# A change to a kernel

A Trainium2 kernel in raw Bass. Each change is traced through the code before it is run; then its result is given, and at the end why.

## The inputs

From the reference program:

~~~python
D_MODEL = 1024
BATCH = 1
SEQ = 512
DEPTH = 2
GRID_W = 64
CTX_LEN = 256
N_EVEN = (DEPTH + 1) // 2
N_ODD = DEPTH // 2
FOURIER_GROUPS = 4
FOURIER_DIM = 128
FOURIER_WIDTH = FOURIER_GROUPS * FOURIER_DIM
NA_HEADS = 8
NA_HEAD_DIM = 64
NA_WIDTH = NA_HEADS * NA_HEAD_DIM
NA_KH_MAX = 8
NA_KW = 16
AB_IN = FOURIER_WIDTH + 3 * NA_WIDTH
AB_OUT = FOURIER_WIDTH + NA_WIDTH
DIFF_HEADS = 8
DIFF_HEAD_DIM = 64
DIFF_V_DIM = 2 * DIFF_HEAD_DIM
DIFF_QK_WIDTH = DIFF_HEADS * 2 * DIFF_HEAD_DIM
DIFF_V_WIDTH = DIFF_HEADS * DIFF_V_DIM
ROPE_THETA = 10000.0
Q_BLOCK = 128
MLP_HIDDEN = 4 * D_MODEL
NORM_EPS = 1e-6
SUBLN_EPS = 1e-5
NEG_INF = -1e30
kernel_name = 'hybrid_fourier_natten_diffattn_dit'
_drawn_inputs = setup_inputs
def setup_inputs(seed: int = 0) -> dict:
    key = jax.random.key(seed)
    ks = jax.random.split(key, 22)
    D = D_MODEL
    def nrm(k, shape, scale):
        return jax.random.normal(k, shape, jnp.float32) * scale
    return {
        'x': nrm(ks[0], (BATCH, SEQ, D), 1.0),
        'c': nrm(ks[1], (BATCH, D), 1.0),
        'ctx': nrm(ks[2], (BATCH, CTX_LEN, D), 1.0),
        'c_ctx': nrm(ks[3], (D,), 1.0),
        'w_mod': nrm(ks[4], (DEPTH, D, 6 * D), 0.5 * D ** -0.5),
        'b_mod': nrm(ks[5], (DEPTH, 6 * D), 0.02),
        'norm_mix_g': 1.0 + nrm(ks[6], (DEPTH, D), 0.02),
        'norm_mlp_g': 1.0 + nrm(ks[7], (DEPTH, D), 0.02),
        'w_mlp_in': nrm(ks[8], (DEPTH, D, MLP_HIDDEN), D ** -0.5),
        'w_mlp_out': nrm(ks[9], (DEPTH, MLP_HIDDEN, D), MLP_HIDDEN ** -0.5),
        'w_in_ab': nrm(ks[10], (N_EVEN, D, AB_IN), D ** -0.5),
        'w_out_ab': nrm(ks[11], (N_EVEN, AB_OUT, D), AB_OUT ** -0.5),
        'na_rpb': nrm(ks[12], (N_EVEN, NA_HEADS, 2 * NA_KH_MAX - 1, 2 * NA_KW - 1), 0.1),
        'w_qkv_diff': nrm(ks[13], (N_ODD, D, 2 * DIFF_QK_WIDTH + DIFF_V_WIDTH), D ** -0.5),
        'w_out_diff': nrm(ks[14], (N_ODD, DIFF_V_WIDTH, D), DIFF_V_WIDTH ** -0.5),
        'diff_lq1': nrm(ks[15], (N_ODD, DIFF_HEAD_DIM), 0.1),
        'diff_lk1': nrm(ks[16], (N_ODD, DIFF_HEAD_DIM), 0.1),
        'diff_lq2': nrm(ks[17], (N_ODD, DIFF_HEAD_DIM), 0.1),
        'diff_lk2': nrm(ks[18], (N_ODD, DIFF_HEAD_DIM), 0.1),
        'diff_subln_g': 1.0 + nrm(ks[19], (N_ODD, DIFF_V_DIM), 0.02),
        'final_norm_g': 1.0 + nrm(ks[20], (D,), 0.02),
    }
def setup_inputs(seed=0):
    import zlib
    import numpy as np
    out = dict(_drawn_inputs(seed))
    spreads = {}
    factors = {'norm_mix_g': 8.0,
     'norm_mlp_g': 4.524,
     'na_rpb': 8.0,
     'diff_lq1': 6.785,
     'diff_lk1': 8.0,
     'diff_lq2': 7.208,
     'diff_lk2': 200.0,
     'diff_subln_g': 200.0,
     'final_norm_g': 25.963}
    for name, (base, spread) in spreads.items():
        noise = np.random.default_rng([zlib.crc32(name.encode()), seed]).standard_normal(out[name].shape)
        drawn = base * np.exp(spread * noise) if base else spread * noise
        out[name] = jnp.asarray(drawn.astype(out[name].dtype))
    for name, factor in factors.items():
        out[name] = (out[name] * factor).astype(out[name].dtype)
    return out
~~~

## The kernel

This version passes the check below. Parts that the changes do not touch are left out, as marked.

~~~python
from contextlib import ExitStack, contextmanager
import numpy as np
import concourse.bass as bass
from concourse import mybir
F32 = mybir.dt.float32
F32R = mybir.dt.float32r
ALU = mybir.AluOpType
ACT = mybir.ActivationFunctionType
AX = mybir.AxisListType
P = 128
D = 1024
KT = D // P
LAT, CTX = 512, 256
TOK = LAT + CTX
NT = TOK // P
# ... lines 16 to 40 left out
NTILES = HPAIRS * NT
class Steps:
    def __init__(self, eng, sem):
        self.eng, self.sem, self.n = eng, sem, 0
    def wait(self, ins):
        ins.then_inc(self.sem, 1)
        self.n = self.n + 1
        self.eng.wait_ge(self.sem, self.n)
# ... lines 49 to 55 left out
def build(nc, t):
    ctx = ExitStack()
    with ctx:
        base = 16512
        def at(name, shape, dt, offset):
            return nc.alloc_sbuf_tensor_at(name, shape, dt, offset=offset)
        size = lambda *shape: int(np.prod(shape)) * 4
# ... lines 63 to 70 left out
        scr = rest + 2 * size(TOK, KT)
# ... lines 72 to 74 left out
        h_hi, h_lo = h[:, :, 0], h[:, :, 1]
        raw = at("raw", [P, SLOTS, 1024], F32, raw_at)
        w_hi = at("w_hi", [P, SLOTS, 1024], F32R, whi_at)
        w_lo = at("w_lo", [P, SLOTS, 1024], F32R, wlo_at)
        c_off = [con_at]
        def const(name, shape, dt=F32):
            o = c_off[0]
            c_off[0] += (size(*shape[1:]) + 31) // 32 * 32
            assert c_off[0] <= rest
            return at(name, shape, dt, o)
        ident = const("ident", [P, P])
        ones_r = const("ones", [P, P], F32R)
        mods = const("mods", [P, 24, 2, 4])
        b_mod = const("b_mod_sb", [P, 24, 4])
        gains = const("gains", [P, 5, KT])
        gs = const("gs", [P, 4, 2, KT])
# ... lines 91 to 97 stand in the diff
        dft_lo = const("dft_lo", [P, 256], F32R)
        lam_in = const("lam_in", [HD, 4])
        lam_t = const("lam_t", [P, 8])
        subg = const("subg", [P, 2])
        ctmp = at("ctmp", [P, KT, 2], F32, mod_at)
        mod_ring = at("mod_ring", [P, RING, 512], F32, mod_at)
        mod_acc = at("mod_acc", [P, 2, 512], F32, mod_at + size(RING, 512))
        acc_lo = at("acc_lo", [P, 2, 512], F32R, mod_at + size(RING, 512))
        acc_hi = at("acc_hi", [P, 2, 512], F32R, mod_at + size(RING + 2, 512))
        cact_wide = at("cact_wide", [P, KT, 32], F32, mod_at + size(2, 512))
        big = at("mod_big", [P, 3, KT, 512], F32, rest)
        mod_late = at("mod_late", [P, KT, 512], F32, scr)
        mod_w = [big[:, i] for i in range(3)] + [mod_late[:]]
        early_acc = [at(f"early_acc{i}", [P, 2, 512], F32, rest + size(8 + i, TOK) + size(i, 256)) for i in range(2)]
        early_lo = [at(f"early_lo{i}", [P, 2, 512], F32R, rest + size(8 + i, TOK) + size(i, 256)) for i in range(2)]
        hid_hi = at("hid_hi", [P, KT, TOK], F32R, rest)
        hid_lo = at("hid_lo", [P, KT, TOK], F32R, rest + size(KT, TOK))
        out_t = at("out_t", [P, KT, LAT], F32, raw_at)
        rows_last = at("rows_last", [P, 256], F32, a_at)
        x_gain = at("x_gain", [P, 3, 256], F32, a_at + size(256))
# ... lines 118 to 124 stand in the diff
        f_hi = at("f_hi", [P, 4, TOK], F32R, rest)
        f_lo = at("f_lo", [P, 4, TOK], F32R, rest + size(4, TOK))
        y_hi, y_lo = f_hi, f_lo
        u_at = rest + 2 * size(4, TOK)
        u_hi = at("u_hi", [P, NT, 4, 256], F32R, u_at)
        u_lo = at("u_lo", [P, NT, 4, 256], F32R, u_at + size(NT, 4, 256))
        u_sum = at("u_sum", [P, NT, 4, 256], F32, u_at + size(NT, 4, 256))
        dft_raw = at("dft_raw", [P, 256], F32, mod_at)
        assert u_at + 2 * size(NT, 4, 256) <= mod_at + size(RING, 512)
        v0 = at("v0", [P, NT, 512], F32, u_at)
        v0s = at("v0s", [P, 3, 512], F32, u_at + size(NT, 512))
        pr_at = u_at + size(NT + 3, 512)
        prob0 = at("prob0", [P, 4, 512], F32, pr_at)
        pt0 = at("pt0", [P, 4, 512], F32, pr_at + size(4, 512))
        bias_at = pr_at + size(8, 512) + size(256)
# ... lines 140 to 145 left out
        bias_hi = [[at(f"bias_hi{i}{v}", [P, 256], F32R,
                       dft_at + i * size(256) if v == 2 else hi_at + size(2 * i + v, 256)) for v in range(3)]
# ... lines 148 to 164 left out
        v1 = at("v1", [P, NT, D], F32, rest + size(HEADS, LAT + TOK))
        cs_at = rest + size(HEADS, LAT + TOK) + size(NT, D)
# ... lines 167 to 175 left out
        aturn = [at(f"aturn{p}", [P, NT, 256], F32, turn_at + p * size(NT, 256)) for p in range(2)]
        o_raw = at("o_raw", [P, HEADS, LAT], F32, turn_at + 2 * size(NT, 256))
        assert turn_at + 2 * size(NT, 256) + size(HEADS, LAT) <= raw_at
# ... lines 179 to 195 left out
        ps = ctx.enter_context(nc.psum_tensor("ps", [P, 8, 512], F32))
        ones = ones_r[:].bitcast(F32)
        def sem(name):
            return ctx.enter_context(nc.semaphore(name))
# ... lines 200 to 215 left out
        group_ok = sem("group_ok")
        half_summed = sem("half_summed")
        half_out = sem("half_out")
        half_turned = sem("half_turned")
        ones_ok = sem("ones_ok")
        lam_mm = sem("lam_mm")
        lam_exp = sem("lam_exp")
        lam_ok = sem("lam_ok")
        relu_made = sem("relu_made")
        relu_used = sem("relu_used")
        hid_made = sem("hid_made")
        x_added = sem("x_added")
        first_done = sem("first_done")
        first_added = sem("first_added")
        sq_made = sem("sq_made")
# ... lines 231 to 237 stand in the diff
        h_made = sem("h_made")
        out_made = sem("out_made")
        out_pool = sem("out_pool")
        gain_made = sem("gain_made")
        rows_copied = sem("rows_copied")
        out_stored = sem("out_stored")
        dsteps = sem("dsteps")
        f_hi_s = sem("f_hi_s")
        f_out = sem("f_out")
        qk_out = sem("qk_out")
        dft_hi_s = sem("dft_hi_s")
        dft_lo_s = sem("dft_lo_s")
        u_mm = sem("u_mm")
        u_hi_s = sem("u_hi_s")
        u_copy_s = sem("u_copy_s")
# ... lines 253 to 291 left out
        c1 = sem("c1")
# ... lines 293 to 332 left out
        def span(g):
            return 512 if g % NT < 4 else 256
# ... lines 335 to 352 left out
        def f_parts(i):
            for bank, c0, n in both if i < 3 else even:
                lat = max(0, min(LAT, c0 + n) - c0)
                if lat:
                    yield bank, 0, lat, (lambda buf, c0=c0, n=lat: buf[:, i, 0:LAT].rearrange(
                        "p (s q r) -> p q s r", s=2, r=4)[:, c0 // ROWS:(c0 + n) // ROWS])
                if lat < n:
                    yield bank, lat, n - lat, lambda buf, c0=c0 + lat, n=n - lat: buf[:, i, c0:c0 + n]
        def f_ps(i, bank, c0, n):
            src = ps[:, 2 * f_pair(i) + bank, c0:c0 + n]
            return src.rearrange("p (q s r) -> p q s r", s=2, r=4) if bank == 0 or c0 == 0 and i == 3 else src
# ... lines 364 to 384 left out
        def width(s):
            return s.stop - s.start
# ... lines 387 to 392 left out
        def _(sp):
# ... lines 394 to 401 left out
            for dst, name in ((ident, "ident"), (lam_in, "lam"), (b_mod, "b_mod"), (gains, "gains"), (mask, "mask"),
# ... lines 403 to 473 left out
            sp.wait_ge(norm_rows, 6)
# ... lines 475 to 499 left out
        def _(pool):
            def low(u, s, pieces=1):
                pool.wait_ge(hi_made, u + 1)
                for p in range(pieces):
                    sl = slice(p * (1024 // pieces), (p + 1) * (1024 // pieces))
                    ins = nc.gpsimd.tensor_tensor(w_lo[:, s, sl], raw[:, s, sl], w_hi[:, s, sl].bitcast(F32),
                                                  op=ALU.subtract)
# ... lines 507 to 510 left out
            def norm(i, nxt):
                if i:
                    low(nxt + AHEAD, (nxt + AHEAD) % SLOTS, 4)
                tok = part(i, 1)[3]
                for k in range(KT):
# ... lines 516 to 520 left out
                    nc.gpsimd.tensor_tensor(h_lo[:, k, tok], tmp_b[:, k % 2, tok], h_hi[:, k, tok].bitcast(F32),
                                            op=ALU.subtract).then_inc(h_made, 1)
# ... lines 523 to 534 left out
            def bias_masked(hp):
                pool.wait_ge(bias_in[hp % 2], 32 * (hp // 2 + 1))
                for i in range(2):
                    bv = bias[:, hp % 2, i].rearrange("p v (c r) -> p v c r", r=ROWS)
                    for v in range(3):
                        ins = nc.gpsimd.tensor_tensor(bv[:, v], mask[:, v].unsqueeze(2).broadcast_to([P, 32, ROWS]),
                                                      bv[:, v], op=ALU.subtract)
                ins.then_inc(bias_ok, 1)
                pool.wait_ge(bias_ok, hp + 1)
            def bias_low(hp, v):
                for i in range(2):
                    pool.wait_ge(bh_made, 6 * hp + 2 * v + i + 1)
                    nc.gpsimd.tensor_tensor(bias_lo[:, hp % 2, i, v], bias[:, hp % 2, i, v], bias_hi[i][v][:].bitcast(F32),
                                            op=ALU.subtract).then_inc(bl_made, 1)
            def heads_low(hp):
# ... lines 550 to 552 left out
                nc.gpsimd.tensor_tensor(q_lo[hp][:], q0[:, hp], q_hi[hp][:].bitcast(F32), op=ALU.subtract).then_inc(ql_made, 1)
                pool.wait_ge(kh_made, hp + 1)
                nc.gpsimd.tensor_tensor(k_lo[hp][:], k0[:, hp], k_hi[hp][:].bitcast(F32), op=ALU.subtract).then_inc(kl_made, 1)
            def out_low(j):
                hp, sl = j // 3, slice(256 * (j % 3), 256 * (j % 3) + 256)
                pool.wait_ge(oh_made, j + 1)
                nc.gpsimd.tensor_tensor(o0_lo[:, hp, sl], o0_raw[j % 2][:], o0_hi[:, hp, sl].bitcast(F32),
                                        op=ALU.subtract).then_inc(ol_made, 1)
# ... lines 561 to 595 left out
            def keys_low1(h):
                pool.wait_ge(kh1, h + 1)
                for sl in (slice(0, 384), slice(384, TOK)):
                    ins = nc.gpsimd.tensor_tensor(akl[h % 2][:, sl], k1[:, h, sl], akh[h % 2][:, sl].bitcast(F32),
                                                  op=ALU.subtract)
                ins.then_inc(kl1, 1)
            def queries_low1(h):
                pool.wait_ge(qh1, h + 1)
                for sl in (slice(0, 256), slice(256, LAT)):
                    ins = nc.gpsimd.tensor_tensor(aql[h % 2][:, sl], q1[:, h, sl], aqh[h % 2][:, sl].bitcast(F32),
                                                  op=ALU.subtract)
                ins.then_inc(ql1, 1)
            def out_square(m):
                pool.wait_ge(o1, m + 1)
                sl = slice(256 * (m % 2), 256 * (m % 2) + 256)
                ins = nc.gpsimd.tensor_tensor(osq[m // 2][:, sl], o_raw[:, m // 2, sl], o_raw[:, m // 2, sl], op=ALU.mult)
# ... lines 612 to 635 left out
            for k in range(5, KT):
                pool.wait_ge(gain_made, k - 4)
                nc.gpsimd.tensor_tensor(out_t[:, k, 256:LAT], x_gain[:, k - 5], rows_last[:], op=ALU.mult).then_inc(out_pool, 1)
        @block.scalar
        def _(act):
# ... lines 641 to 659 left out
            def squares_part(i, m, j):
                x, _, cols, tok = part(i, j)
# ... lines 662 to 669 left out
                nc.scalar.activation(tmp_b[:, m % 2, tok], x[:, m, cols], ACT.Square).then_inc(sqp_made[j], 1)
            def norm_root(i, j):
                c = slice(part(i, j)[3].start // P, part(i, j)[3].stop // P)
                act.wait_ge(norm_sum, 2 * i + j + 1)
                nc.scalar.activation(stat[:, 40 + c.start:40 + c.stop], ps[:, 6 + j, 0:width(c)],
                                     ACT.Sqrt, bias=eps_c[:, 0:1], scale=1.0 / D).then_inc(norm_sqrt, 1)
            def h_high(i, j, k):
                _, v, _, tok = part(i, j)
# ... lines 678 to 681 left out
                if j:
                    if k >= 2:
                        act.wait_ge(h_made, step(i, 1, k - 2) + 1)
                    nc.scalar.activation(tmp_b[:, k % 2, tok], tmp_a[:, k % 2, tok], ACT.Identity, bias=shift)
                nc.scalar.activation(h_hi[:, k, tok], tmp_a[:, k % 2, tok], ACT.Identity, bias=shift).then_inc(hh_made, 1)
# ... lines 687 to 709 left out
            def last_tail():
# ... lines 711 to 719 left out
                act.wait_ge(norm_rows, 10)
                nc.scalar.activation(rows_last[:], ps[:, 7, 0:256], ACT.Copy).then_inc(rows_copied, 1)
            def mlp(layer):
                u0 = FIRST[f"mlp{layer}"]
                def blk(b, first, last):
                    for i in range(12 if last else 16):
# ... lines 726 to 728 left out
                        if i < 8:
# ... lines 730 to 734 left out
                            for bank, c0, n in chunks:
                                ins = nc.scalar.activation(tmp_a[:, i % 2, c0:c0 + n],
# ... lines 737 to 768 left out
            nc.scalar.activation(stat[:, 63:64], eps_c[:, 0:1], ACT.Sqrt)
# ... lines 770 to 787 left out
            for i in range(4):
# ... lines 789 to 792 left out
                for bank, c0, n, cols in f_parts(i):
                    ins = nc.scalar.activation(cols(f_hi), f_ps(i, bank, c0, n), ACT.Copy)
# ... lines 795 to 799 left out
            for name, dst, scale in (("q0", q0, -1.0 / 8), ("k0", k0, 1.0)):
                for i in range(4):
# ... lines 802 to 804 left out
                    for bank, c0, n in even:
                        ins = nc.scalar.activation(dst[:, i, c0:c0 + n], ps[:, 2 * (u % 2) + bank, 0:n],
# ... lines 807 to 851 left out
            def exps0(g, i):
# ... lines 853 to 856 left out
                nc.scalar.activation(prob0[:, c, 0:w], ps[:, c, 0:w], ACT.Exp, scale=-1.0, bias=stat[:, c:c + 1],
                                     accum_out=stat[:, 4 + c:5 + c]).then_inc(e_made, 1)
# ... lines 859 to 868 left out
            nc.scalar.activation(ident_r[:], ident[:], ACT.Copy).then_inc(ident_ok, 1)
# ... lines 870 to 875 left out
            nc.scalar.activation(stat[:, 62:63], eps_c[:, 0:1], ACT.Exp)
            act.wait_ge(unit_done, FIRST["out0"])
            for n in range(NT):
                nc.scalar.activation(v0[:, n], ps[:, V0_BANK[n]], ACT.Copy).then_inc(v0_out, 1)
            for g in range(NTILES + 5):
                hp, t_ = g // NT, g % NT
# ... lines 882 to 897 left out
            nc.scalar.activation(stat[:, 63:64], eps_c[:, 0:1], ACT.Sqrt)
# ... lines 899 to 914 left out
            for j in range(2):
                for i in range(4 - j):
                    high_u(FIRST["v1"] + 4 * j + i + AHEAD)
                if j == 0:
                    act.wait_ge(rope_done, 1)
                    act.wait_ge(unit_done, FIRST["v1"] + 4)
                    for n in range(NT):
                        nc.scalar.activation(v1[:, n, 0:512], ps[:, V1_BANK[0][n]], ACT.Copy).then_inc(v1_out, 1)
            nc.scalar.activation(stat[:, 62:63], eps_c[:, 0:1], ACT.Exp)
# ... lines 924 to 927 left out
            for n in range(0, NT, 2):
# ... lines 929 to 941 left out
            def exps(n, i):
# ... lines 943 to 946 left out
                total = stat[:, 22 + n % 3:23 + n % 3] if i else l_first[:, n:n + 1]
                nc.scalar.activation(aprob[:, n % 3, i], scores_ps(n)[:, TOK * i:TOK * i + TOK], ACT.Exp, scale=-1.0,
                                     bias=stat[:, c:c + 1], accum_out=total).then_inc(e1, 1)
# ... lines 950 to 964 left out
            nc.scalar.activation(stat[:, 63:64], eps_c[:, 0:1], ACT.Sqrt)
# ... lines 966 to 989 left out
        def _(dve):
            st = Steps(dve, dsteps)
            V = nc.vector
            tt = V.tensor_tensor
            def mod_step(k, target, vs):
                dve.wait_ge(mod_in[k % RING], target)
                w = mod_ring[:, k % RING]
                for v in range(vs):
                    if k == 0:
                        ins = V.tensor_scalar(mod_acc[:, v], w, cact[:, 0, v:v + 1], None, ALU.mult)
                    else:
                        dve.wait_ge(dsteps, st.n + 1 - vs)
                        ins = V.scalar_tensor_tensor(out=mod_acc[:, v], in0=w, scalar=cact[:, k, v:v + 1],
                                                     in1=mod_acc[:, v], op0=ALU.mult, op1=ALU.add)
                    ins.then_inc(dsteps, 1)
                    st.n = st.n + 1
                dve.wait_ge(dsteps, st.n)
                dve.sem_inc(mod_used, 1)
                if k == KT - 1:
                    st.wait(V.tensor_copy(acc_hi[:, 0:vs], mod_acc[:, 0:vs]))
                    tt(acc_lo[:, 0:vs], mod_acc[:, 0:vs], acc_hi[:, 0:vs].bitcast(F32), op=ALU.subtract).then_inc(mod_summed, 1)
            def early_steps(m, ks):
                acc = early_acc[m % 2]
                for k in ks:
                    dve.wait_ge(big_in[2][k // 4], mod_slot(m)[1])
                    for v in range(2):
                        if k == 0:
                            ins = V.tensor_scalar(acc[:, v], mod_w[2][:, k], cact[:, 0, v:v + 1], None, ALU.mult)
                        else:
                            dve.wait_ge(dsteps, st.n - 1)
                            ins = V.scalar_tensor_tensor(out=acc[:, v], in0=mod_w[2][:, k], scalar=cact[:, k, v:v + 1],
                                                         in1=acc[:, v], op0=ALU.mult, op1=ALU.add)
                        ins.then_inc(dsteps, 1)
                        st.n = st.n + 1
                    if k % 4 == 3:
                        dve.wait_ge(dsteps, st.n)
                        dve.sem_inc(early_used, 1)
            def early_split(m):
                st.wait(V.tensor_copy(acc_hi[:], early_acc[m % 2][:]))
                tt(early_lo[m % 2][:], early_acc[m % 2][:], acc_hi[:].bitcast(F32), op=ALU.subtract).then_inc(mod_summed, 1)
            def extract(b, j, vs, m=None):
# ... lines 1031 to 1037 left out
                idb = ident[:].unsqueeze(1).broadcast_to([P, 4, P])
                acc = buf[:].rearrange("p v (c q) -> p v c q", c=4)
                for v in range(vs):
                    ins = tt(acc[:, v], ps[:, bank + v].rearrange("p (c q) -> p c q", c=4), idb, op=ALU.mult)
                    ins.then_inc(dsteps, 1)
                    st.n = st.n + 1
                dve.wait_ge(dsteps, st.n)
                st.wait(V.tensor_reduce(modr[:, 0:vs], acc[:, 0:vs], AX.X, ALU.add))
                one = bass.ds(m, 1)
                for v in range(vs):
                    ins = tt(mods[:, one, v, :], modr[:, v:v + 1, :], b_mod[:, one, :], op=ALU.add)
                ins.then_inc(mod_done, 1)
            def scales(i, halves=(0, 1)):
                m = 12 * (i // 2) + 2 * (1 + 3 * (i % 2))
                vs = 2 if i < 3 else 1
                for a in halves:
                    dve.wait_ge(mod_done, (2 + 2 * a, PE_MODS, 24, 24)[i])
                    st.wait(V.scalar_tensor_tensor(out=gs[:, i, 0:vs, 4 * a:4 * a + 4], in0=mods[:, m + a, 0:vs, :], scalar=1.0,
                                                   in1=gains[:, i, 4 * a:4 * a + 4].unsqueeze(1).broadcast_to([P, vs, 4]),
                                                   op0=ALU.add, op1=ALU.mult))
            def sum_squares(i, m):
                n = NORM_TOK[i]
                dve.wait_ge(sq_made, WHOLE[i] + m + 1)
                if m == 0 and i:
                    V.tensor_copy(ssum[:, 0:n], tmp_b[:, 0, 0:n]).then_inc(sq_summed, 1)
                else:
                    dve.wait_ge(sq_summed, WHOLE[i] + m)
                    tt(ssum[:, 0:n], ssum[:, 0:n], tmp_b[:, m % 2, 0:n], op=ALU.add).then_inc(sq_summed, 1)
            def sum_part(i, m, j):
                tok = part(i, j)[3]
                dve.wait_ge(sqp_made[j], HALF[i] + m - SPLIT[i] + 1)
                dve.wait_ge(sq_summed, WHOLE[i] + SPLIT[i])
                if m > SPLIT[i]:
                    dve.wait_ge(sqp_summed[j], HALF[i] + m - SPLIT[i])
                tt(ssum[:, tok], ssum[:, tok], tmp_b[:, m % 2, tok], op=ALU.add).then_inc(sqp_summed[j], 1)
            def norm_root(i, j):
# ... lines 1074 to 1082 stand in the diff
                if j == 0:
                    dve.wait_ge(first_done, 4 * (i - 1) + m - 3)
                    dve.wait_ge(x_added, ADDED[i] + 4)
                else:
                    dve.wait_ge(unit_done, u + 1)
                    dve.wait_ge(x_added, ADDED[i] + m)
                V.scalar_tensor_tensor(out=x[:, m, cols], in0=ps[:, 2 * (u % 2) + j, 0:width(cols)],
                                       scalar=gate((i - 1) // 2, 2 if i % 2 else 5, v, m), in1=x[:, m, cols],
                                       op0=ALU.mult, op1=ALU.add).then_inc(x_added if j else first_added, 1)
            def t_part(i, j, k):
                x, v, cols, tok = part(i, j)
                if k == 0:
                    dve.wait_ge(norm_rows, 2 * i + j + 1)
                if k >= 2:
                    dve.wait_ge(h_made if j == 0 else hh_made, step(i, j, k - 2) + 1)
                V.scalar_tensor_tensor(out=tmp_a[:, k % 2, tok], in0=x[:, k, cols], scalar=gs[:, i, v, k:k + 1],
                                       in1=ps[:, 6 + j, 0:width(cols)], op0=ALU.mult, op1=ALU.mult).then_inc(t_made, 1)
            def h_low(i, k):
                _, v, _, tok = part(i, 0)
# ... lines 1102 to 1104 left out
                V.scalar_tensor_tensor(out=h_lo[:, k, tok], in0=tmp_a[:, k % 2, tok], scalar=gate(i // 2, 3 * (i % 2), v, k),
                                       in1=h_hi[:, k, tok].bitcast(F32), op0=ALU.add, op1=ALU.subtract).then_inc(h_made, 1)
# ... lines 1107 to 1158 left out
            def result(j, k):
                cols = part(4, j)[2]
                V.scalar_tensor_tensor(out=out_t[:, k, cols], in0=xl[:, k, cols], scalar=gains[:, 4, k:k + 1],
                                       in1=ps[:, 6 + j, 0:width(cols)], op0=ALU.mult, op1=ALU.mult).then_inc(out_made, 1)
            def last_tail():
# ... lines 1164 to 1166 left out
                dve.wait_ge(norm_rows, 9)
# ... lines 1168 to 1175 left out
                dve.wait_ge(norm_rows, 10)
# ... lines 1177 to 1179 left out
            def add_x(layer, units, par, i, m, count):
# ... lines 1181 to 1187 left out
                for x, v, bank, cols in pieces:
                    ins = V.scalar_tensor_tensor(out=x, in0=ps[:, 2 * par + bank, cols], scalar=gate(layer, m, v, i),
                                                 in1=x, op0=ALU.mult, op1=ALU.add)
                ins.then_inc(x_added, 1)
            def hidden(layer, b, i):
# ... lines 1193 to 1197 left out
                ins = tt(tmp_b[:, i % 2, 0:n], tmp_a[:, i % 2, 0:n], tmp_a[:, i % 2, 0:n], op=ALU.mult)
                ins.then_inc(relu_used, 1)
                dve.wait_ge(relu_used, a + 1)
                st.wait(V.tensor_copy(hid_hi[:, i, 0:n], tmp_b[:, i % 2, 0:n]))
                tt(hid_lo[:, i, 0:n], tmp_b[:, i % 2, 0:n], hid_hi[:, i, 0:n].bitcast(F32),
                   op=ALU.subtract).then_inc(hid_made, 1)
            def mlp(layer):
# ... lines 1205 to 1226 left out
                with st.loop(HID_BLOCKS - 1, 8 + (16 + 4 + 2 * (8 + 3) if layer == 0 else 0)) as b:
# ... lines 1228 to 1230 left out
            st.wait(V.memset(cact_wide[:], 0.0))
            st.wait(V.memset(mod_acc[:, 0, 0:P], 1.0))
            st.wait(V.tensor_copy(ones_r[:], mod_acc[:, 0, 0:P]))
            V.memset(eps_c[:, 0:1], EPS)
            st.wait(V.memset(eps_c[:, 1:2], SUB_EPS))
            dve.sem_inc(ones_ok, 1)
            dve.wait_ge(exp_c, 1)
            st.wait(V.tensor_scalar(ctmp[:], ctmp[:], 1.0, None, ALU.add))
            st.wait(V.reciprocal(ctmp[:], ctmp[:]))
            st.wait(tt(cact[:], cond[:], ctmp[:], op=ALU.mult))
            V.tensor_copy(cact_wide[:, :, 0:2], cact[:]).then_inc(cact_ok, 1)
            def half_add(m):
                dve.wait_ge(half_turned, half_index(m) + 1)
                c = chunk_of(m)
                tt(mods[:, c], ps[:, mod_banks(m)[1], 0:8].rearrange("p (c v) -> p v c", v=2),
                   b_mod[:, c].unsqueeze(1).broadcast_to([P, 2, 4]), op=ALU.add).then_inc(mod_done, 1)
            dve.wait_ge(x_in, 32)
            tt(ssum[:, 0:LAT], xl[:, 0], xl[:, 0], op=ALU.mult).then_inc(sq_made, 1)
            tt(ssum[:, LAT:TOK], xc[:, 0], xc[:, 0], op=ALU.mult).then_inc(sq_summed, 1)
            sum_squares(0, 1)
            sum_squares(0, 2)
# ... lines 1252 to 1257 stand in the diff
                sum_squares(0, m)
            for m in (6, 7):
                for j in range(2):
                    sum_part(0, m, j)
            half_add(0)
            dve.wait_ge(lam_exp, 1)
            st.wait(V.scalar_tensor_tensor(out=lam_t[:, 4:5], in0=lam_t[:, 3:4], scalar=LAM_INIT,
                                           in1=lam_t[:, 2:3], op0=ALU.subtract, op1=ALU.subtract))
            norm_root(0, 0)
            norm_root(0, 1)
            half_add(1)
            scales(0, (0,))
            first_norm(0)
            half_add(2)
            half_add(3)
            scales(0, (1,))
            first_norm(1)
            def f_low(i):
                u = FIRST["f"] + i
                dve.wait_ge(f_hi_s, i + 1)
                for bank, c0, n, cols in f_parts(i):
                    ins = tt(cols(f_lo), f_ps(i, bank, c0, n), cols(f_hi).bitcast(F32), op=ALU.subtract)
# ... lines 1280 to 1288 left out
            tt(dft_lo[:], dft_raw[:], dft_hi[:].bitcast(F32), op=ALU.subtract).then_inc(dft_lo_s, 1)
# ... lines 1290 to 1300 left out
            for m in range(4):
                dve.wait_ge(u_hi_s, m + 1)
                tt(u_pair(u_lo, 4 + m // 2, m % 2), ps[:, V_BANK[m]], u_pair(u_hi, 4 + m // 2, m % 2).bitcast(F32),
                   op=ALU.subtract).then_inc(u_lo_s, 1)
            for p in range(5):
                if p < 4:
# ... lines 1307 to 1309 left out
                    for e in range(2):
                        tt(u_pair(u_sum, 2 * half + e, g), u_pair(u_sum, 2 * half + 1, g), ps[:, V_BANK[(5 + 2 * p) % 6]],
                           op=ALU.subtract if e else ALU.add).then_inc(u_sum_s, 1)
                if p:
                    g, half = fold(p - 1)
                    for e in range(2):
                        dve.wait_ge(u_hi_s, 3 + 2 * p + e)
                        tt(u_pair(u_lo, 2 * half + e, g), u_pair(u_sum, 2 * half + e, g),
                           u_pair(u_hi, 2 * half + e, g).bitcast(F32), op=ALU.subtract).then_inc(u_lo_s, 1)
            scales(1)
            for g in range(2):
                dve.wait_ge(y_hi_s, 1 + g)
                sl = slice(2 * g, 2 * g + 2)
                tt(y_lo[:, sl, LAT:TOK], ps[:, 4 + g].rearrange("p (g c) -> p g c", g=2),
                   y_hi[:, sl, LAT:TOK].bitcast(F32), op=ALU.subtract).then_inc(y_lo_s, 1)
            for e in range(2):
                for g in range(4):
                    dve.wait_ge(y_hi_s, 3 + 4 * e + (g | 1))
                    tt(y_half(y_lo, g, e), y_ps(g, e), y_half(y_hi, g, e).bitcast(F32),
                       op=ALU.subtract).then_inc(y_lo_s, 1)
            def least(g, i):
                dve.wait_ge(s_made, 2 * g + i + 1)
                c = 2 * (g % 2) + i
                V.tensor_reduce(stat[:, c:c + 1], ps[:, c, 0:span(g)], AX.X, ALU.min).then_inc(m_made, 1)
            def inverse(g):
# ... lines 1335 to 1338 left out
                V.reciprocal(stat[:, r:r + 2], stat[:, c:c + 2]).then_inc(r_made, 1)
            def turned(g, i):
                dve.wait_ge(tr_made, 2 * g + i + 1)
                if g >= 2:
                    dve.wait_ge(pv_made, g - 1)
                V.tensor_copy(pt0[:, 2 * (g % 2) + i, 0:span(g)], ps[:, 4 + i, 0:span(g)]).then_inc(th_made, 1)
            def out_scaled(j):
                dve.wait_ge(rows_out, j + 1)
                tt(o0_raw[j % 2][:], ps[:, 6 + j % 2, 0:256], o0_raw[j % 2][:], op=ALU.mult).then_inc(od_made, 1)
            for g in range(NTILES + 4):
                if g < NTILES:
                    least(g, 0)
                    least(g, 1)
                if 1 <= g <= NTILES:
                    inverse(g - 1)
                    turned(g - 1, 0)
# ... lines 1355 to 1360 stand in the diff
                add_x(0, u + 1, u % 2, i, 2, i)
                if i:
                    sum_squares(1, i - 1)
            tail(1)
            norm(1)
            mlp(0)
            tail(2, lambda: extract(HID_BLOCKS - 1, 2, MOD_VS[2]), lambda: scales(2))
            norm(2)
            scales(3)
            dve.wait_ge(table_in, 16 * 3)
            swap = [(i + 16) % 32 for i in range(32)]
            for i in range(16):
                u = FIRST["k1"] + i
                src = ps[:, 2 * (i % 3), 0:LAT]
                dst = k1[:, i, 0:LAT] if i < 8 else q1[:, i - 8]
                f = 1.0 if i < 8 else -1.0 / 8
                dve.wait_ge(unit_done, u + 1)
                st.wait(V.stream_shuffle(rt[:, 0], src, swap))
                V.scalar_tensor_tensor(out=rt[:, 1], in0=src, scalar=f, in1=cosb[:], op0=ALU.mult,
                                       op1=ALU.mult).then_inc(rope_read, 1)
                st.wait(V.scalar_tensor_tensor(out=rt[:, 2], in0=rt[:, 0], scalar=f, in1=sinb[:], op0=ALU.mult, op1=ALU.mult))
                dve.wait_ge(rope_read, i + 1)
                st.wait(tt(dst, rt[:, 1], rt[:, 2], op=ALU.add))
            dve.sem_inc(rope_done, 1)
            for n in range(1, NT, 2):
                if n < NT - 1:
# ... lines 1387 to 1390 left out
            def least1(n):
                for i in range(2):
                    dve.wait_ge(s1, 2 * n + 2)
                    c = 16 + 2 * (n % 2) + i
                    V.tensor_reduce(stat[:, c:c + 1], scores_ps(n)[:, TOK * i:TOK * i + TOK], AX.X, ALU.min).then_inc(m1, 1)
            def ratio(n):
                dve.wait_ge(e1, 2 * n + 2)
                c, d = 22 + n % 3, 28 + 2 * (n % 3)
                st.wait(V.reciprocal(stat[:, d:d + 1], stat[:, c:c + 1]))
                st.wait(V.tensor_scalar(stat[:, d + 1:d + 2], stat[:, d:d + 1], lam_t[:, 4:5], l_first[:, n:n + 1],
                                        ALU.mult, ALU.mult))
            def combine(n):
                d = 29 + 2 * (n % 3)
                V.scalar_tensor_tensor(out=aprob[:, n % 3, 0], in0=aprob[:, n % 3, 1], scalar=stat[:, d:d + 1],
                                       in1=aprob[:, n % 3, 0], op0=ALU.mult, op1=ALU.add).then_inc(a1, 1)
            def eps_terms(out, n0, n1):
                l_heads = l_first[:, n0:n1].rearrange("p (h t) -> p h t", t=4)
                V.scalar_tensor_tensor(out=out, in0=l_heads, scalar=SUB_EPS * P, in1=l_heads, op0=ALU.mult,
                                       op1=ALU.mult).then_inc(leps_ok, 1)
# ... lines 1410 to 1412 left out
            for n in range(N1):
# ... lines 1414 to 1417 left out
                if n == N1 - 3:
                    st.wait(V.tensor_copy(pick[:], ident[:]))
                    st.wait(V.memset(l_wide[:, :, HEADS - 1:], 1.0))
# ... lines 1421 to 1423 left out
            def head_scales(g):
                dve.wait_ge(sub_sqrt, g + 1)
                st.wait(V.reciprocal(sub_r[:, 1, g], sub_r[:, 0, g]))
                st.wait(V.tensor_copy(sub_rh[:, g], sub_r[:, 1, g]))
                tt(sub_rl[:, g], sub_r[:, 1, g], sub_rh[:, g].bitcast(F32), op=ALU.subtract).then_inc(sub_rec, 1)
            head_scales(0)
            for h in range(HEADS + 1):
                if h == 5:
                    head_scales(1)
                if h < HEADS:
# ... lines 1434 to 1436 left out
                    tt(sub_x[:, h % 2], o_raw[:, h], ps[:, 4 + h % 2], op=ALU.mult).then_inc(sub_t, 1)
                if h >= 1:
                    dve.wait_ge(sub_hi, h)
                    V.scalar_tensor_tensor(out=o1_lo[:, h - 1], in0=sub_x[:, (h - 1) % 2], scalar=subg[:, 1:2],
                                           in1=o1_hi[:, h - 1].bitcast(F32), op0=ALU.mult,
                                           op1=ALU.subtract).then_inc(sub_lo, 1)
# ... lines 1443 to 1452 left out
        def _(pe):
            mm = nc.tensor.matmul
            def three(out, a, b, start, stop, last=None):
                mm(out, a[0], b[1], start=start, stop=False)
                mm(out, a[1], b[0], start=False, stop=False)
                return mm(out, a[0], b[0], start=False, stop=stop)
            def unit(u, s, par, hi, lo, chunks, k_wait=None):
                pe.wait_ge(lo_made, u + 1)
                for k in range(KT):
# ... lines 1462 to 1464 left out
                    for bank, c0, n in chunks:
                        ins = three(ps[:, 2 * par + bank, 0:n], w, (hi(k)[:, c0:c0 + n], lo(k)[:, c0:c0 + n]),
                                    k == 0, k == KT - 1)
                ins.then_inc(unit_done, 1)
            def unit_pair(u, s, par, hi, lo, chunks, second_free, k_wait):
                order = [(0, 0), (0, 1), (1, 0), (1, 1)] + [(j, k) for k in range(2, 6) for j in range(2)]
                for j, k in order + [(0, 6), (0, 7), (1, 6), (1, 7)]:
# ... lines 1472 to 1478 left out
                    for bank, c0, n in chunks:
                        ins = three(ps[:, 2 * ((par + j) % 2) + bank, 0:n], w, (hi(k)[:, c0:c0 + n], lo(k)[:, c0:c0 + n]),
# ... lines 1481 to 1483 left out
            h_t = (lambda k: h_hi[:, k], lambda k: h_lo[:, k])
            hid_t = (lambda k: hid_hi[:, k], lambda k: hid_lo[:, k])
            def mod_mm(b, j):
                pe.wait_ge(mod_done, PE_MODS + 3 * b + j)
                pe.wait_ge(mod_summed, 4 + 3 * b + j + 1)
                for v in range(MOD_VS[j]):
                    mm(ps[:, 4 + v], ones_r[:], acc_lo[:, v], start=True, stop=False)
                    ins = mm(ps[:, 4 + v], ones_r[:], acc_hi[:, v], start=False, stop=True)
                ins.then_inc(mod_rows, 1)
            def norm_sums(i, j):
                tok = part(i, j)[3]
                pe.wait_ge(sqp_summed[j], HALF[i] + KT - SPLIT[i])
                for c in range(tok.start // P, tok.stop // P):
                    o = c - tok.start // P
                    ins = mm(ps[:, 6 + j, o:o + 1], ssum[:, P * c:P * c + P], ones[:, 0:1], start=True, stop=True)
# ... lines 1499 to 1507 stand in the diff
                    if j == 0:
                        pe.wait_ge(lo_made, u + m + 1)
                    if m < 2 and j == 0:
                        pe.wait_ge(x_added, ADDED[i] + 3 + m)
                    elif m >= 2 and j == 0:
                        pe.wait_ge(first_added, 4 * (i - 1) + m - 1)
                    elif m >= 2:
                        pe.wait_ge(x_added, ADDED[i] + 3 + m)
                    for k in range(KT):
                        ins = three(ps[:, 2 * ((u + m) % 2) + j, 0:width(tok)],
                                    (w_hi[:, s, P * k:P * k + P], w_lo[:, s, P * k:P * k + P]),
                                    (hi(k)[:, tok], lo(k)[:, tok]), k == 0, k == KT - 1)
                    ins.then_inc(unit_done if j else first_done, 1)
                half(0, 0)
                if after_first:
                    after_first()
# ... lines 1524 to 1531 left out
            def first_three(i, u, pairs):
# ... lines 1533 to 1536 left out
                for p in range(2):
                    tok = part(i, p)[3]
                    bank, col = (p, 0) if i < 3 else (0, tok.start)
# ... lines 1540 to 1543 left out
                    for j, k in again if p else order:
# ... lines 1545 to 1549 left out
                        ins = three(ps[:, 2 * pairs[j] + bank, col:col + width(tok)], w,
                                    (h_hi[:, k, tok], h_lo[:, k, tok]), k == 0, k == KT - 1)
# ... lines 1552 to 1557 left out
            def head_three(p, steps):
                tok = part(0, p)[3]
                for j, k in steps:
# ... lines 1561 to 1565 left out
                    ins = three(ps[:, 2 * f_pair(j) + p, 0:width(tok)], w,
                                (h_hi[:, k, tok], h_lo[:, k, tok]), k == 0, k == KT - 1)
                    if p and k == KT - 1:
                        ins.then_inc(unit_done, 1)
            def values(u, j, start, stop, banks_free=None, order=range(NT), banks=V_BANK, full=None):
                s = u % SLOTS
                pe.wait_ge(lo_made, u + 1)
                for n in order:
# ... lines 1574 to 1580 left out
                    if full and n < NT - 1:
# ... lines 1582 to 1623 left out
            def half_mm(m):
# ... lines 1625 to 1629 left out
                for j in range(2):
                    pe.wait_ge(big_in[i][j], target)
                    for g in range(4):
                        k = 4 * j + g
                        ins = mm(ps[32 * g:32 * g + 32, mod_banks(m)[0]], cact_wide[:, k], mod_w[i][:, k],
                                 start=j == 0, stop=j == 1)
                ins.then_inc(half_summed, 1)
            def early_mm(m):
# ... lines 1638 to 1640 left out
                for v in range(2):
                    mm(ps[:, 6 + v], ones_r[:], early_lo[m % 2][:, v], start=True, stop=False)
                    ins = mm(ps[:, 6 + v], ones_r[:], acc_hi[:, v], start=False, stop=True)
                ins.then_inc(mod_rows, 1)
            def half_turn(m):
# ... lines 1646 to 1652 left out
                for c in range(4):
                    ins = mm(ps[:, mod_banks(m)[1], 2 * c:2 * c + 2], mod_acc[:, m % 2, P * c:P * c + P], group_sum[:],
# ... lines 1655 to 1657 left out
            def hold(n, bank):
                for _ in range(n):
                    mm(ps[:, bank].rearrange("p (c q) -> p c q", c=4), ones_r[:],
                       ones_r[:].unsqueeze(1).broadcast_to([P, 4, P]), start=True, stop=True)
# ... lines 1662 to 1664 left out
            mm(ps[:, 6, 0:2], ones[0:HD, :], lam_t[0:HD, 0:2], start=True, stop=True).then_inc(lam_mm, 1)
# ... lines 1666 to 1714 left out
            def spectrum(m):
# ... lines 1716 to 1725 left out
                def tokens(buf, g):
                    if m < 4:
                        return buf[:, g, P * (4 + m // 2):P * (5 + m // 2)]
                    c0 = 256 * side + P * half
                    return buf[:, g, c0:c0 + P]
# ... lines 1731 to 1735 left out
            for m in range(2 * NT):
# ... lines 1737 to 1748 left out
            for e in range(2):
# ... lines 1750 to 1752 left out
                for g in range(4):
                    if e == 0 and g % 2 == 0:
                        pe.wait_ge(u_lo_s, 7 + 2 * g)
                    elif g == 0:
                        pe.wait_ge(u_lo_s, 2 * NT)
# ... lines 1758 to 1767 left out
            for i in range(4):
                values(FIRST["v0"] + i, i, i == 0, i == 3, None if i else y_free, range(NT) if i else (0, 1, 4, 5, 2, 3),
                       V0_BANK)
            def scores(g):
                hp, t_ = g // NT, g % NT
# ... lines 1773 to 1779 left out
                tok = slice(P * t_, P * t_ + P)
                if t_ < 4:
                    v = VARIANT[t_]
                    pe.wait_ge(bl_made, 6 * hp + 2 * v + 2)
                    for i in range(2):
                        o = ps[:, 2 * (g % 2) + i, 0:256]
                        mm(o, ident_r[:], bias_lo[:, hp % 2, i, v], start=True, stop=False)
                        mm(o, ident_r[:], bias_hi[i][v][:], start=False, stop=False)
                for j, ks in enumerate(keys(t_)):
                    for n, (a, b) in enumerate(((q_lo, k_hi), (q_hi, k_lo), (q_hi, k_hi))):
                        for i in range(2):
                            ins = mm(ps[:, 2 * (g % 2) + i, 256 * j:256 * j + 256], a[hp][64 * i:64 * i + 64, tok],
# ... lines 1792 to 1794 left out
            def turn(g, i):
# ... lines 1796 to 1800 left out
                for c in range(span(g) // P):
                    ins = nc.tensor.transpose(ps[:, 4 + i, P * c:P * c + P], prob0[:, 2 * (g % 2) + i, P * c:P * c + P],
                                              ident[:])
                ins.then_inc(tr_made, 1)
            def weigh(g):
                hp, t_, b = g // NT, g % NT, 6 + g // 2 % 2
                pe.wait_ge(th_made, 2 * g + 2)
                pe.wait_ge(r_made, g + 1)
                if g == 0:
                    pe.wait_ge(v0_out, NT)
# ... lines 1811 to 1820 left out
                c0 = P * (g % 2)
                for i in range(2):
                    r = 8 + 2 * (g % 4) + i
                    mm(ps[64 * i:64 * i + 64, b, 256 + c0:256 + c0 + P], stat[:, r:r + 1].broadcast_to([P, HD]), ident[:],
                       start=True, stop=True)
                for c, v in enumerate(vs):
                    for i in range(2):
                        h = 2 * hp + i
                        ins = mm(ps[64 * i:64 * i + 64, b, c0:c0 + P], v[:, HD * h:HD * h + HD],
# ... lines 1830 to 1866 left out
            for i in range(4):
                values(FIRST["v1"] + i, i, i == 0, i == 3, None if i else rope_free, range(NT) if i else (4, 5, 1, 3, 2, 0))
            for i in range(4):
                values(FIRST["v1"] + 4 + i, i, i == 0, i == 3, None if i else half_free,
                       range(NT) if i else (2, 3, 0, 1, 4, 5), V1_BANK[1], v1_full if i == 3 else None)
            def scores1(n):
# ... lines 1873 to 1878 left out
                elif n == 0:
                    pe.wait_ge(v1_out, NT + 1)
                else:
                    pe.wait_ge(v1_out, NT + 2)
                    pe.wait_ge(v1_dve, 2)
                tok = slice(P * (n % 4), P * (n % 4) + P)
                def score(i, keys, j):
                    a, b = ((aql, akh), (aqh, akl), (aqh, akh))[j]
                    return mm(scores_ps(n)[:, TOK * i + keys.start:TOK * i + keys.stop], a[p][64 * i:64 * i + 64, tok],
# ... lines 1888 to 1903 left out
            def turn1(n, j):
# ... lines 1905 to 1908 left out
                else:
                    pe.wait_ge(v1_out, NT + 3)
                for c in range(3):
                    ins = nc.tensor.transpose(turn_ps[:, P * c:P * c + P],
                                              aprob[:, n % 3, 0, P * (3 * j + c):P * (3 * j + c) + P], ident[:])
                ins.then_inc(tr1, 1)
            def weigh1(m, j):
# ... lines 1916 to 1919 left out
                for c in range(3 * j, 3 * j + 3):
                    ins = mm(out_ps, v1[:, c, P * h:P * h + P], aturn[m % 2][:, c], start=c == 0, stop=c == NT - 1)
                if j:
                    ins.then_inc(pv1, 1)
            def sub_sums(h):
                g = h // (HEADS - 1)
                pe.wait_ge(sub_sq, h + 1)
                for q in range(4):
                    w = ones[:, 0:32] if g else oneh[:, h]
                    mm(ps[32 * q:32 * q + 32, g, 0:P], w, osq[h][:, P * q:P * q + P], start=h in (0, HEADS - 1), stop=False)
                if h >= HEADS - 2:
                    pe.wait_ge(leps_ok, g + 1)
                    for q in range(4):
                        w = l_eps[:, N1 - 4 + q:N1 - 3 + q].broadcast_to([P, 32]) if g else l_wide[:, q]
                        ins = mm(ps[32 * q:32 * q + 32, g, 0:P], w, ident[:], start=False, stop=True)
# ... lines 1935 to 1939 left out
            for _ in range(HOLD):
                mm(ps[:, 7].rearrange("p (c q) -> p c q", c=4), ones_r[:],
                   ones_r[:].unsqueeze(1).broadcast_to([P, 4, P]), start=True, stop=True)
# ... lines 1943 to 1960 left out
            def spread_head(h):
# ... lines 1962 to 1965 left out
                for q in range(4):
                    w = pick[:, 32 * q + c:32 * q + c + 1].broadcast_to([P, P])
                    mm(ps[:, 4 + h % 2, P * q:P * q + P], w, sub_rl[:, g], start=True, stop=False)
                    ins = mm(ps[:, 4 + h % 2, P * q:P * q + P], w, sub_rh[:, g], start=False, stop=True)
# ... lines 1970 to 2008 left out
def _tables():
# ... lines 2010 to 2040 left out
    return units, dict(dft128=dft128, cos=cos, sin=sin, mask=mask, ident=np.eye(P, dtype=np.float32),
# ... lines 2042 to 2080 left out
    data = _layout({k: np.asarray(v) for k, v in inputs.items()})
# ... lines 2082 to 2090 left out
~~~

## The check

Each version is built for the chip and then run in the instruction-level simulator with its race detector on. The run must end, and the outputs must be finite and agree with the reference within bounds. A version can fail by a data race, a semaphore race, a deadlock, NaN or inf, wrong values, a read of memory that it has not written, or a refusal by the build. The simulator fills memory that was never written with NaN and refuses most reads of bytes that still belong to an earlier tile.

## Change 1, to the kernel above

~~~diff
--- before.py
+++ after.py
@@ -91,7 +91,9 @@
         cond = const("cond", [P, KT, 2])
         cact = const("cact", [P, KT, 2])
         eps_c = const("eps_c", [P, 2])
+        stat_at = c_off[0]
         stat = const("stat", [P, 64])
+        stat_r = at("stat_r", [P, 64], F32R, stat_at)
         modr = const("modr", [P, 2, 4])
         dft_at = c_off[0]
         dft_hi = const("dft_hi", [P, 256], F32R)
@@ -118,7 +120,7 @@
         tmp_a = at("tmp_a", [P, 2, TOK], F32, scr)
         tmp_b = at("tmp_b", [P, 2, TOK], F32, scr + size(2, TOK))
         ssum = at("ssum", [P, TOK], F32, scr + size(4, TOK))
-        diag = at("diag", [P, NT, P], F32, scr + size(5, TOK))
+        ident_n = at("ident_n", [P, P], F32R, dft_at)
         assert scr + size(6, TOK) <= mod_at
         q0 = at("q0", [P, 4, TOK], F32, x_at)
         k0 = at("k0", [P, 4, TOK], F32, x_at + size(4, TOK))
@@ -231,7 +233,7 @@
         sq_summed = sem("sq_summed")
         norm_sum = sem("norm_sum")
         norm_sqrt = sem("norm_sqrt")
-        norm_diag = sem("norm_diag")
+        norm_split = sem("norm_split")
         norm_rows = sem("norm_rows")
         t_made = sem("t_made")
         hh_made = sem("hh_made")
@@ -1074,9 +1076,9 @@
                 c0, c1 = part(i, j)[3].start // P, part(i, j)[3].stop // P
                 dve.wait_ge(norm_sqrt, 2 * i + j + 1)
                 st.wait(V.reciprocal(stat[:, 48 + c0:48 + c1], stat[:, 40 + c0:40 + c1]))
-                for c in range(c0, c1):
-                    ins = V.tensor_scalar(diag[:, c], ident[:], stat[:, 48 + c:49 + c], None, ALU.mult)
-                ins.then_inc(norm_diag, 1)
+                st.wait(V.tensor_copy(stat_r[:, 54 + c0:54 + c1], stat[:, 48 + c0:48 + c1]))
+                tt(stat_r[:, c0:c1], stat[:, 48 + c0:48 + c1], stat[:, 54 + c0:54 + c1],
+                   op=ALU.subtract).then_inc(norm_split, 1)
             def add_part(i, m, j):
                 x, v, cols, _ = part(i, j)
                 u = FIRST[{1: "mlp0", 2: "k1", 3: "mlp1"}[i]] - 8 + m if i < 4 else UNITS - 8 + m
@@ -1252,6 +1254,7 @@
             dve.wait_ge(consts_in, 16 * 6)
             lam = lam_in[:].rearrange("p (a b) -> p a b", b=2)
             tt(lam_t[0:HD, 0:2], lam[:, :, 0], lam[:, :, 1], op=ALU.mult).then_inc(lam_ok, 1)
+            st.wait(V.tensor_copy(ident_n[:], ident[:]))
             V.tensor_reduce(group_sum[:], ident[:].rearrange("p (g v) -> p v g", g=4)[:, 0:2], AX.X, ALU.add).then_inc(group_ok, 1)
             V.tensor_scalar(subg[:, 1:2], subg[:, 0:1], 1.0 - LAM_INIT, None, ALU.mult)
             for m in range(3, 6):
@@ -1355,6 +1358,7 @@
                     turned(g - 1, 1)
                 if g >= 5 and g % 2:
                     out_scaled((g - 5) // 2)
+            st.wait(V.tensor_copy(ident_n[:], ident[:]))
             dve.wait_ge(xr_in, 32)
             for i in range(4):
                 u = FIRST["out0"] + i
@@ -1499,9 +1503,12 @@
                 ins.then_inc(norm_sum, 1)
             def norm_spread(i, j):
                 tok = part(i, j)[3]
-                pe.wait_ge(norm_diag, 2 * i + j + 1)
-                mm(ps[:, 6 + j, 0:width(tok)], ones, diag[:].rearrange("p c q -> p (c q)")[:, tok],
-                   start=True, stop=True).then_inc(norm_rows, 1)
+                pe.wait_ge(norm_split, 2 * i + j + 1)
+                for c in range(tok.start // P, tok.stop // P):
+                    o = ps[:, 6 + j, P * c - tok.start:P * c - tok.start + P]
+                    mm(o, stat_r[:, c:c + 1].broadcast_to([P, P]), ident_n[:], start=True, stop=False)
+                    ins = mm(o, stat_r[:, 54 + c:55 + c].broadcast_to([P, P]), ident_n[:], start=False, stop=True)
+                ins.then_inc(norm_rows, 1)
             def tail(i, u, hi, lo, after_first=None):
                 def half(m, j):
                     s, tok = (u + m) % SLOTS, part(i, j)[3]
~~~

### Trace

1. The hunks in order:
- Constants: `stat_r`, an F32R name over `stat`'s 256 bytes per partition. `at()` adds no constant space.
- Scratch: `diag` goes, and `ident_n` [P,128] F32R sits at `dft_at`, the first 512 B of `dft_hi`.
- Semaphore: `norm_diag` becomes `norm_split`.
- DVE `norm_root`: a rounded copy into columns 54+c, the rest into columns c.
- DVE prologue: `ident_n` written from `ident`.
- DVE after attention 0: `ident_n` written again.
- PE `norm_spread`: per 128-token chunk, two F32R matmuls into bank 6+j.

2. Columns. c runs over 0..5, so the new ranges are 54..59 (high) and 0..5 (low). Norm roots use 40..45 and 48..53. The dummy activations write 62 and 63. Attention 0 uses 0..3 (minimum), 4..7 (sum) and 8..15 (`r = 8 + 2 * (g % 4) + i`). Attention 1 uses 16..19, 22..24 and 28..33. Only columns 0..5 meet another printed use, and the printed lines never touch 54..59 otherwise.

3. Can columns 0..5 of norm 0 be overwritten by attention 0 before PE reads them? The first writer is `least(0, 0)` on DVE. Before it, DVE ran `t_part(0, j, 0)`, which waits `norm_rows >= 1` and `>= 2`. That increment rides on the last matmul of each spread, and matmuls complete in order. ACT's `accum_out` into columns 4..7 follows `least` through the minimum it needs as bias. Both orders hold.

4. The other direction: norm 1 writes columns 0..5 after attention 0. Readers of 0..3 are the ACT exps, whose completion is `e_made`. DVE's `inverse(23)` reciprocates the last sums, and its wait is on left-out lines, but `turned(23, i)` waits `tr_made >= 48`. PE transposed `prob0` from those exps, so the exps are finished. The earlier reciprocal reads of columns 4..7 are on the same queue. Is the same-engine read-then-write separated? `st.wait` after the second `ident_n` copy, then add_x waits and root steps, lie between them.

5. The `norm_root` chain. The reciprocal is under `st.wait`; the rounded copy is under `st.wait`; then the subtract reads 48+c and 54+c, both complete. For i=0, j=0 `norm_split` reaches 1, for j=1 it reaches 2, and for i=4, j=1 it reaches 10. `pe.wait_ge(norm_split, 2 * i + j + 1)` asks for exactly 1, 2, ..., 10. The increment sits on the subtract, and the high copy was waited for before it, so one wait covers both operands.

6. Reuse from norm i to i+1: DVE overwrites 54..59 only after `t_part(i, j, 0)` saw `norm_rows` at 2i+j+1. The two parts of one norm write disjoint columns, since c0..c1 are disjoint. PE reading part 0 while DVE writes part 1 touches different bytes.

7. Step counts. The roots now use one more `dsteps` increment, and the prologue and post-attention copies one each. `st.loop(HID_BLOCKS - 1, 8 + ...)` carries a fixed count per trip. Does a norm root fall inside it? `hidden` contributes the 8; `tail(1)`, `norm(1)` and `tail(2, ...)` stand outside `mlp(0)`. The constant remains valid. `mod_step` waits on relative `st.n`, so a shifted base does no harm.

8. `ident_n` at first use. DVE has waited `consts_in >= 96`, and the adjacent `group_sum` reduce reads `ident` under the same wait. The copy is waited for, then norm 0's `norm_split` carries it to PE. `dft_hi` later takes these bytes. Its writing line is left out. DVE's `dft_lo` subtraction follows the `f_low` definition, `dft_hi_s` is declared beside `f_hi_s` and `f_out`, and a conversion after the first h work would be ordered by `norm_rows` → `t_made` → ACT. Nothing printed puts it earlier, but the exact place is not shown.

9. `ident_n` at the second write. The bytes hold `bias_hi[0][2]` (`dft_at + i * size(256) if v == 2`, i=0). Who still reads them? PE in `scores`, last at hp=3; DVE passed `least(23, 1)`, waiting `s_made >= 48`, so those matmuls are done. Pool's `bias_low` reads them before `bl_made`, which PE waited for before the same scores. ACT wrote them before `bh_made`. All three are transitively before the copy. Norms 1 to 4 need the copy to survive. The MLP's hidden, weight and modulation buffers lie in `rest`, the weight slots and `mod_at`; of the printed attention 1 buffers `v1` lies in `rest`, and `aturn` and `o_raw` end by `raw_at`. Places of `pick`, `l_wide`, `sub_r` and similar are left out, a remaining uncertainty.

10. Matmul arithmetic. Both operands are F32R, matching the pair `pick[...].broadcast_to([P, P])` with `sub_rl`. out[m, n] = sum over k of stat[k, c] × ident[k, n] = stat[n, c] for every m, which is the row formerly made by ones times diag. High plus low restores nearly the full fp32 value; the low part's rounding is far below what the split h products need.

11. PSUM. For the part of 512 tokens at 0, c = 0, 1, 2, 3 and the columns are 0:128, 128:256, 256:384, 384:512, inside one 2 KiB bank. Does the second chunk's `start=True` damage the first? It clears bits and not data, and the first group has already stopped. Each chunk's second matmul directly follows its own start, so it accumulates properly. The norm sums in the bank were read by ACT before `norm_sqrt`, which precedes `norm_split`.

12. Operand legality. The subtract reads `stat_r[:, 54 + c0:54 + c1]` without `.bitcast(F32)`, unlike its neighbours. Is it refused or misread? The rounded value is stored in fp32 form and is unchanged when read as F32R; the Trainium skill does not say that VectorE refuses such an input. Both inputs are SBUF tensors starting at partition 0, so no quadrant mismatch arises. This is a small build risk.

13. Removed `diag`: nothing printed still names it or `norm_diag`. The dropped wait on `norm_diag` is replaced one for one.

14. Weighing: the riskiest new access is `ident_n` over `dft_hi` and `bias_hi[0][2]`. `dve.wait_ge(s_made, 2 * g + i + 1)` closes the overwrite after attention 0, and `norm_rows` closes the norm reads. No printed line yields a fault; left-out placements in layer 1 and the uncast F32R input keep some doubt. The forecast is a pass.

Verdict before the run: it passes the check (chance of passing: 77 in 100).

### Result

The version read memory that it had not written, or went out of bounds.

~~~text
RuntimeError: Attempt to read data for sbuf tensor stat_64 (id: 21) accessed memory that's potentially conflicting with
  - stat_r_65 (line 61, 
~~~

## Trying a fix

The message says that a read through `stat` met memory held by `stat_r`; it is cut before the reading instruction and the exact bytes. Change 1 set it off with `stat_r = at("stat_r", [P, 64], F32R, stat_at)`, a second allocation over live `stat`. In `norm_root` the rounded copy writes `stat_r` columns 54 up, bytes 216 up, and the subtract at once reads `stat[:, 48 + c0:48 + c1]`, bytes 192 up. Those columns are disjoint, so either the check works in coarser blocks, likely 32 bytes or more, or a left-out line reads a column that `stat_r` wrote. A repair can supply F32R storage outside `stat`. The bytes of removed `diag` suit: same producer, same reader, same waits, and no constant space. Column 0 of each 128-wide chunk takes the high part, column 1 the low.

~~~diff
--- before.py
+++ after.py
@@ -92,7 +92,5 @@
         cact = const("cact", [P, KT, 2])
         eps_c = const("eps_c", [P, 2])
-        stat_at = c_off[0]
         stat = const("stat", [P, 64])
-        stat_r = at("stat_r", [P, 64], F32R, stat_at)
         modr = const("modr", [P, 2, 4])
         dft_at = c_off[0]
@@ -121,4 +119,5 @@
         tmp_b = at("tmp_b", [P, 2, TOK], F32, scr + size(2, TOK))
         ssum = at("ssum", [P, TOK], F32, scr + size(4, TOK))
+        stat_r = at("stat_r", [P, NT, P], F32R, scr + size(5, TOK))
         ident_n = at("ident_n", [P, P], F32R, dft_at)
         assert scr + size(6, TOK) <= mod_at
@@ -1077,6 +1076,6 @@
                 dve.wait_ge(norm_sqrt, 2 * i + j + 1)
                 st.wait(V.reciprocal(stat[:, 48 + c0:48 + c1], stat[:, 40 + c0:40 + c1]))
-                st.wait(V.tensor_copy(stat_r[:, 54 + c0:54 + c1], stat[:, 48 + c0:48 + c1]))
-                tt(stat_r[:, c0:c1], stat[:, 48 + c0:48 + c1], stat[:, 54 + c0:54 + c1],
+                st.wait(V.tensor_copy(stat_r[:, c0:c1, 0], stat[:, 48 + c0:48 + c1]))
+                tt(stat_r[:, c0:c1, 1], stat[:, 48 + c0:48 + c1], stat_r[:, c0:c1, 0].bitcast(F32),
                    op=ALU.subtract).then_inc(norm_split, 1)
             def add_part(i, m, j):
@@ -1507,6 +1506,6 @@
                 for c in range(tok.start // P, tok.stop // P):
                     o = ps[:, 6 + j, P * c - tok.start:P * c - tok.start + P]
-                    mm(o, stat_r[:, c:c + 1].broadcast_to([P, P]), ident_n[:], start=True, stop=False)
-                    ins = mm(o, stat_r[:, 54 + c:55 + c].broadcast_to([P, P]), ident_n[:], start=False, stop=True)
+                    mm(o, stat_r[:, c, 1:2].broadcast_to([P, P]), ident_n[:], start=True, stop=False)
+                    ins = mm(o, stat_r[:, c, 0:1].broadcast_to([P, P]), ident_n[:], start=False, stop=True)
                 ins.then_inc(norm_rows, 1)
             def tail(i, u, hi, lo, after_first=None):
~~~

No second name lies over `stat` any more, so its reads cannot meet `stat_r`. The new tile touches eight bytes in each old `diag` chunk, at the same points of the program, and `size(6, TOK)` still covers it. Counts of `dsteps` and `norm_split` stay. Remaining risks are the strided bitcast operand and the places in `dft_at` that left-out lines may use while `ident_n` must survive. A pass is more likely than not. Chance of passing: 76 in 100.

The patched version passed the check.

The pass confirms that `stat_r` outside `stat` satisfies the check; the patched version was not run on a chip. It removes the read that the check refused, with values and order unchanged, so it quiets the check and mends nothing that a chip would meet; it gives up placing the split in `stat`. The cause was a guess. "Those columns are disjoint" leaves out the subtract's second input, `stat[:, 54 + c0:54 + c1]`, exactly the bytes just written through `stat_r`. Neither coarser blocks nor a left-out reader is needed.

## Why change 1 failed

In `norm_root`, `V.tensor_copy(stat_r[:, 54 + c0:54 + c1], ...)` writes the high part, so those bytes now belong to `stat_r`. The subtract takes its second input as `stat[:, 54 + c0:54 + c1]`, the same bytes under the other name. The deciding rule is the check's: most reads of bytes that still belong to another tile are refused, this subtract's among them. Nothing printed writes columns 54 to 59 through `stat`, so the first call, `norm_root(0, 0)`, already meets the fault.

Before the change `stat` had one name, and the scaled rows went into `diag`, read as `diag`. The patch reads the high part as `stat_r[:, c0:c1, 0].bitcast(F32)`, the name that wrote it, and that also holds in its new place.

By the code a chip would have read the same rounded values in the failing version, since both names share an address and `st.wait` completes the copy before the subtraction. Only the checker objects; no chip run is shown.

The trace in hindsight. Step 12 went wrong. It states that the subtraction reads `stat_r[:, 54 + c0:54 + c1]` without a bitcast, but the diff prints `stat[:, 54 + c0:54 + c1]`. The misquoted operand turned a name conflict into a question about the F32R dtype. Step 5 saw the same read as "48+c and 54+c, both complete" and tested only its order, not the tensor name. Step 2 looked for collisions between users of the columns but not between the two names.

The neighbouring splits keep the name of the rounded tensor, as in `sub_rh[:, g].bitcast(F32)`, and comparing the new lines with them would have shown the slip before the run. Step 14 says "No printed line yields a fault", which is false: the printed subtraction does. It put the risk on `ident_n`, and the patched version keeps both `ident_n` copies unchanged and passes.

To carry over. When a change lays a second tensor name over existing bytes, copy each operand's name exactly from the diff and check that every read uses the name that last wrote those bytes, with a bitcast if another dtype is wanted. Ordering the write before the read does not satisfy this checker.
